# Stick-breaking value differences: row shift staged through a DRAM buffer, later subtraction, and moved PSUM evacuations

A Trainium2 kernel in Tile, reviewed for correctness before it was run.

## The reference

~~~python
import math
import jax, jax.numpy as jnp
from jax import lax
import numpy as np
D_MODEL = 1024
BATCH = 1
SEQ = 1024
DEPTH = 2
HEAD_DIM = 64
D_MIX = D_MODEL
HA = (D_MIX // 2) // (2 * HEAD_DIM)
HB = (D_MIX // 4) // HEAD_DIM
HC = (D_MIX // 4) // HEAD_DIM
WA = HA * 2 * HEAD_DIM
WB = HB * HEAD_DIM
WC = HC * HEAD_DIM
ROT_DIM = HEAD_DIM // 4
ROPE_THETA = 500000.0
Q_BLOCK = 128
LN_EPS = 1e-5
SUBLN_EPS = 1e-5
DEEPNORM_ALPHA = (2 * DEPTH) ** 0.25
DEEPNORM_BETA = (8 * DEPTH) ** -0.25
SPLIT_SIZES = (WA, WA, WA, WA, WB, WB, WB, HB, WB, WC, WC, WC, WC)
VALUE_SEGMENTS = (2, 6, 11)
D_IN = sum(SPLIT_SIZES)
SPLIT_POINTS = tuple(int(v) for v in np.cumsum(SPLIT_SIZES)[:-1])
kernel_name = 'hybrid_diff_fox_stickbreak_heads'
def _layernorm(t, g, b):
    tf = t.astype(jnp.float32)
    mu = jnp.mean(tf, -1, keepdims=True)
    var = jnp.mean(jnp.square(tf - mu), -1, keepdims=True)
    out = (tf - mu) * lax.rsqrt(var + LN_EPS) * g.astype(jnp.float32) + b.astype(jnp.float32)
    return out.astype(t.dtype)
def _rope_tables(seq):
    inv = ROPE_THETA ** (-jnp.arange(0, ROT_DIM, 2, dtype=jnp.float32) / ROT_DIM)
    ang = jnp.arange(seq, dtype=jnp.float32)[:, None] * inv[None, :]
    return jnp.cos(ang), jnp.sin(ang)
def _partial_rope(t, cos, sin):
    half = ROT_DIM // 2
    x1 = t[..., :half].astype(jnp.float32)
    x2 = t[..., half:ROT_DIM].astype(jnp.float32)
    r1 = (x1 * cos - x2 * sin).astype(t.dtype)
    r2 = (x2 * cos + x1 * sin).astype(t.dtype)
    return jnp.concatenate([r1, r2, t[..., ROT_DIM:]], axis=-1)
def _split_heads(t, n_heads):
    b_, s_, w_ = t.shape
    return t.reshape(b_, s_, n_heads, w_ // n_heads).transpose(0, 2, 1, 3)
def _to_blocks(t):
    b_, h_, s_ = t.shape[:3]
    t = t.reshape((b_, h_, s_ // Q_BLOCK, Q_BLOCK) + t.shape[3:])
    return jnp.moveaxis(t, 2, 0)
def _from_blocks(t):
    nb, b_, h_, blk, dv = t.shape
    return t.transpose(1, 0, 3, 2, 4).reshape(b_, nb * blk, h_ * dv)
def _differential_attention(q1, q2, k1, k2, v, lam):
    seq = k1.shape[2]
    kpos = jnp.arange(seq)
    starts = jnp.arange(seq // Q_BLOCK) * Q_BLOCK
    scale = HEAD_DIM ** -0.5
    def block(args):
        q1b, q2b, start = args
        qpos = start + jnp.arange(Q_BLOCK)
        causal = kpos[None, :] <= qpos[:, None]
        s1 = jnp.einsum('bhqd,bhkd->bhqk', q1b, k1).astype(jnp.float32) * scale
        s2 = jnp.einsum('bhqd,bhkd->bhqk', q2b, k2).astype(jnp.float32) * scale
        p1 = jax.nn.softmax(jnp.where(causal, s1, -jnp.inf), axis=-1)
        p2 = jax.nn.softmax(jnp.where(causal, s2, -jnp.inf), axis=-1)
        w = (p1 - lam * p2).astype(v.dtype)
        return jnp.einsum('bhqk,bhkd->bhqd', w, v)
    return lax.map(block, (_to_blocks(q1), _to_blocks(q2), starts))
def _forgetting_attention(q, k, v, cum_logf):
    seq = k.shape[2]
    kpos = jnp.arange(seq)
    starts = jnp.arange(seq // Q_BLOCK) * Q_BLOCK
    scale = HEAD_DIM ** -0.5
    def block(args):
        qb, cqb, start = args
        qpos = start + jnp.arange(Q_BLOCK)
        causal = kpos[None, :] <= qpos[:, None]
        s = jnp.einsum('bhqd,bhkd->bhqk', qb, k).astype(jnp.float32) * scale
        logits = s + cqb[..., :, None] - cum_logf[..., None, :]
        p = jax.nn.softmax(jnp.where(causal, logits, -jnp.inf), axis=-1)
        return jnp.einsum('bhqk,bhkd->bhqd', p.astype(v.dtype), v)
    return lax.map(block, (_to_blocks(q), _to_blocks(cum_logf), starts))
def _stick_breaking_attention(q, k, v):
    seq = k.shape[2]
    kpos = jnp.arange(seq)
    starts = jnp.arange(seq // Q_BLOCK) * Q_BLOCK
    scale = HEAD_DIM ** -0.5
    def block(args):
        qb, start = args
        qpos = start + jnp.arange(Q_BLOCK)
        strict = kpos[None, :] < qpos[:, None]
        z = jnp.einsum('bhqd,bhkd->bhqk', qb, k).astype(jnp.float32) * scale
        log_fail = jnp.where(strict, jax.nn.log_sigmoid(-z), 0.0)
        after = lax.cumsum(log_fail, axis=3, reverse=True) - log_fail
        weights = jnp.where(strict, jnp.exp(jax.nn.log_sigmoid(z) + after), 0.0)
        return jnp.einsum('bhqk,bhkd->bhqd', weights.astype(v.dtype), v)
    return lax.map(block, (_to_blocks(q), starts))
def setup_inputs(seed: int = 0) -> dict:
    key = jax.random.key(seed)
    ks = jax.random.split(key, 13)
    x = jax.random.normal(ks[0], (BATCH, SEQ, D_MODEL), jnp.float32)
    ln_in_g = 1.0 + 0.02 * jax.random.normal(ks[1], (D_MODEL,), jnp.float32)
    ln_in_b = 0.02 * jax.random.normal(ks[2], (D_MODEL,), jnp.float32)
    col_scale = jnp.concatenate([
        jnp.full((n,), DEEPNORM_BETA if i in VALUE_SEGMENTS else 1.0, jnp.float32)
        for i, n in enumerate(SPLIT_SIZES)])
    w_in = (jax.random.normal(ks[3], (DEPTH, D_MODEL, D_IN), jnp.float32)
            * (D_MODEL ** -0.5) * col_scale)
    b_forget = 1.0 + 0.1 * jax.random.normal(ks[4], (DEPTH, HB), jnp.float32)
    lambda_q1 = 0.1 * jax.random.normal(ks[5], (DEPTH, HEAD_DIM), jnp.float32)
    lambda_k1 = 0.1 * jax.random.normal(ks[6], (DEPTH, HEAD_DIM), jnp.float32)
    lambda_q2 = 0.1 * jax.random.normal(ks[7], (DEPTH, HEAD_DIM), jnp.float32)
    lambda_k2 = 0.1 * jax.random.normal(ks[8], (DEPTH, HEAD_DIM), jnp.float32)
    subln_g = 1.0 + 0.02 * jax.random.normal(ks[9], (DEPTH, 2 * HEAD_DIM), jnp.float32)
    w_out = (jax.random.normal(ks[10], (DEPTH, D_MIX, D_MODEL), jnp.float32)
             * (D_MIX ** -0.5) * DEEPNORM_BETA)
    ln_g = 1.0 + 0.02 * jax.random.normal(ks[11], (DEPTH, D_MODEL), jnp.float32)
    ln_b = 0.02 * jax.random.normal(ks[12], (DEPTH, D_MODEL), jnp.float32)
    return {'x': x, 'ln_in_g': ln_in_g, 'ln_in_b': ln_in_b, 'w_in': w_in,
            'b_forget': b_forget, 'lambda_q1': lambda_q1, 'lambda_k1': lambda_k1,
            'lambda_q2': lambda_q2, 'lambda_k2': lambda_k2, 'subln_g': subln_g,
            'w_out': w_out, 'ln_g': ln_g, 'ln_b': ln_b}
def reference(x, ln_in_g, ln_in_b, w_in, b_forget, lambda_q1, lambda_k1, lambda_q2,
              lambda_k2, subln_g, w_out, ln_g, ln_b):
    bsz, seq, _ = x.shape
    cos, sin = _rope_tables(seq)
    h = _layernorm(x, ln_in_g, ln_in_b)
    for layer in range(DEPTH):
        proj = jnp.einsum('bsd,de->bse', h, w_in[layer])
        (aq, ak, av, ag, bq, bk, bv, bf, bg, cq, ck, cv, cg) = jnp.split(proj, SPLIT_POINTS, axis=-1)
        qa = _partial_rope(_split_heads(aq, 2 * HA), cos, sin).reshape(bsz, HA, 2, seq, HEAD_DIM)
        ka = _partial_rope(_split_heads(ak, 2 * HA), cos, sin).reshape(bsz, HA, 2, seq, HEAD_DIM)
        va = _split_heads(av, HA)
        lam_init = 0.8 - 0.6 * math.exp(-0.3 * layer)
        lam = (jnp.exp(jnp.sum(lambda_q1[layer].astype(jnp.float32) * lambda_k1[layer].astype(jnp.float32)))
               - jnp.exp(jnp.sum(lambda_q2[layer].astype(jnp.float32) * lambda_k2[layer].astype(jnp.float32)))
               + lam_init)
        oa = _differential_attention(qa[:, :, 0], qa[:, :, 1], ka[:, :, 0], ka[:, :, 1], va, lam)
        oaf = oa.astype(jnp.float32)
        oa = (oaf * lax.rsqrt(jnp.mean(jnp.square(oaf), -1, keepdims=True) + SUBLN_EPS)
              * subln_g[layer].astype(jnp.float32) * (1.0 - lam_init)).astype(h.dtype)
        ya = _from_blocks(oa) * jax.nn.silu(ag)
        logf = jax.nn.log_sigmoid((bf + b_forget[layer]).astype(jnp.float32))
        cum_logf = jnp.cumsum(logf, axis=1).transpose(0, 2, 1)
        ob = _forgetting_attention(_split_heads(bq, HB), _split_heads(bk, HB),
                                   _split_heads(bv, HB), cum_logf)
        yb = _from_blocks(ob) * jax.nn.silu(bg)
        oc = _stick_breaking_attention(_split_heads(cq, HC), _split_heads(ck, HC), _split_heads(cv, HC))
        yc = _from_blocks(oc) * jax.nn.silu(cg)
        y = jnp.einsum('bse,ed->bsd', jnp.concatenate([ya, yb, yc], axis=-1), w_out[layer])
        h = _layernorm(DEEPNORM_ALPHA * h + y, ln_g[layer], ln_b[layer])
    return h
_drawn_inputs = setup_inputs
def setup_inputs(seed=0):
    import zlib
    import numpy as np
    out = dict(_drawn_inputs(seed))
    spreads = {}
    factors = {'b_forget': 64.0,
     'lambda_q1': 5.308,
     'lambda_q2': 3.882,
     'lambda_k2': 5.603,
     'subln_g': 8.0}
    for name, (base, spread) in spreads.items():
        noise = np.random.default_rng([zlib.crc32(name.encode()), seed]).standard_normal(out[name].shape)
        drawn = base * np.exp(spread * noise) if base else spread * noise
        out[name] = __import__('jax').numpy.asarray(drawn.astype(out[name].dtype))
    for name, factor in factors.items():
        out[name] = (out[name] * factor).astype(out[name].dtype)
    return out
~~~

## The kernel before

This version passed the check below.

~~~python
import math
from contextlib import ExitStack
import concourse.bass as bass
import concourse.tile as tile
from concourse import mybir
from concourse._compat import with_exitstack
F32 = mybir.dt.float32
F32R = mybir.dt.float32r
AF = mybir.ActivationFunctionType
ALU = mybir.AluOpType
PSUM = bass.MemoryType.PSUM
DRAM = bass.MemoryType.DRAM
P = 128
D = 1024
S = 1024
NB = S // P
NK = D // P
DEPTH = 2
HALF = 512
EPS = 1e-5
ALPHA = (2 * DEPTH) ** 0.25
QSCALE = 0.125
AQ, AK, AV, AG = 0, 512, 1024, 1536
BQ, BK, BV, BF, BG = 2048, 2304, 2560, 2816, 2820
CQ, CK, CV, CG = 3076, 3332, 3588, 3844
def f32(ap):
    return ap.bitcast(F32)
def row_pieces(n):
    cut = {640: 384, 768: 384, 896: 512, 1024: 512}.get(n, n)
    return [(0, cut)] + ([(cut, n)] if cut < n else [])
SCORE_US = [2 * sum(0.0945 if b - a == P else (b - a) / 2370 for a, b in row_pieces((i + 1) * P)) for i in range(NB)]
PACE = 8.0
LAG = (0, 1, 2, 3, 5)
ORDER = {"A": (4, 3, 2, 0, 1), "B": (4, 3, 2, 0, 1), "C": (4, 3, 2, 0, 1)}
PARTNER = list(range(8, 16)) + list(range(8)) + list(range(16, 32))
@with_exitstack
def tile_trunk(ctx, tc, x, ln_in_g, ln_in_b, w_in, b_forget, lambda_q1, lambda_k1, lambda_q2,
               lambda_k2, subln_g, w_out, ln_g, ln_b, c_ident, c_mask, c_tri, c_rope, out):
    nc = tc.nc
    const = ctx.enter_context(tc.tile_pool(name="const", bufs=1))
    sb = ctx.enter_context(tc.tile_pool(name="sb", bufs=1))
    tiny = ctx.enter_context(tc.tile_pool(name="tiny", bufs=3))
    ps = ctx.enter_context(tc.tile_pool(name="ps", bufs=1, space=PSUM))
    dr = ctx.enter_context(tc.tile_pool(name="dr", bufs=1, space=DRAM))
    bufs = {"hT": 4, "K": 4, "Q1": 8, "Q2": 4, "e": 4, "wT": 2, "v": 2, "praw": 2, "y": 2, "gate": 1,
            "ou": 2, "wraw": 3, "whi": 5, "wlo": 5, "sq": 1, "cos": 1, "sin": 1}
    pbufs = {"acc": 2, "S": 4, "T": 2}
    def big(tag, name, shape=(P, S), dt=F32):
        return sb.tile(list(shape), dt, tag=tag, name=name, bufs=bufs[tag])
    def bank(tag, name, shape=(P, HALF)):
        return ps.tile(list(shape), F32, tag=tag, name=name, bufs=pbufs[tag])
    recent = [None]
    def mm(*args, **kw):
        recent[0] = nc.tensor.matmul(*args, **kw).ins
    ident = const.tile([P, P], F32, name="ident")
    mask = const.tile([P, D + P], F32, name="mask")
    mhalf = const.tile([P, 4], F32, name="mhalf")
    h_dram = [dr.tile([S, D], F32, name=f"h_dram{l}") for l in range(DEPTH)]
    y_dram = [dr.tile([D, S], F32, name=f"y_dram{l}") for l in range(DEPTH)]
    c_dram = [dr.tile([NB * 4, P], F32, name=f"c_dram{l}") for l in range(DEPTH)]
    def pieces(n):
        return [slice(a * D // n, (a + 1) * D // n) for a in range(n)]
    def load_gb(g_row, b_row, key, n=1):
        gt, bt = big("cos", f"lng_{key}"), big("sin", f"lnb_{key}")
        for cs in pieces(n):
            nc.sync.dma_start(gt[:, cs], g_row[cs].partition_broadcast(P))
            nc.sync.dma_start(bt[:, cs], b_row[cs].partition_broadcast(P))
        return gt, bt
    def block_stats(r, key, n):
        mv = tiny.tile([P, 2], F32, tag="mv", name=f"mv_{key}")
        st = tiny.tile([P, 4, 6], F32, tag="st", name=f"st_{key}")
        for a, cs in enumerate(pieces(n)):
            nc.vector.bn_stats(st[:, a, :], r[:, cs])
        nc.vector.bn_aggr(mv, st[:, :n, :])
        rs = tiny.tile([P, 1], F32, tag="rs", name=f"rs_{key}")
        nc.gpsimd.tensor_scalar(rs, mv[:, 1:2], EPS, None, ALU.add)
        nc.gpsimd.tensor_tensor(rs, rs, mhalf[:, 0:1], ALU.pow)
        return mv, rs
    def norm_block(r, gt, bt, key, n=1, done=None):
        mv, rs = block_stats(r, key, max(n, 2))
        for cs in pieces(n):
            nc.vector.scalar_tensor_tensor(r[:, cs], r[:, cs], mv[:, 0:1], gt[:, cs], ALU.subtract, ALU.mult)
        for cs in pieces(n):
            nc.vector.scalar_tensor_tensor(r[:, cs], r[:, cs], rs, bt[:, cs], ALU.mult, ALU.add)
            if done is not None:
                done(cs)
    def new_ht(key):
        return [[big("hT", f"hT_{key}_{a}_{b}", (P, NK, HALF), F32R) for b in range(2)] for a in range(2)]
    def spread(h, blk, hts, key):
        half, c = divmod(blk, 4)
        hi, lo = hts[half]
        cols = slice(c * P, (c + 1) * P)
        for n in range(2):
            t = bank("T", f"ht_ps_{key}_{n}")
            for k in range(4):
                m = (4 * n + k) * P
                nc.tensor.transpose(out=t[:, k * P:(k + 1) * P], in_=h[:, m:m + P], identity=ident)
            t3 = t.rearrange("p (k s) -> p k s", k=4)
            hs = hi[:, 4 * n:4 * n + 4, cols]
            nc.scalar.copy(hs, t3)
            nc.vector.tensor_tensor(lo[:, 4 * n:4 * n + 4, cols], t3, f32(hs), ALU.subtract)
    def split_w(raw, shape, key, tags):
        hi, lo = big(tags[0], f"whi_{key}", shape, F32R), big(tags[1], f"wlo_{key}", shape, F32R)
        nc.scalar.copy(hi, raw)
        nc.gpsimd.tensor_tensor(lo, raw, f32(hi), ALU.subtract)
        return hi, lo
    def load_w(layer, col, n, key, tags=("whi", "wlo")):
        kn = 4 if n == P else 2
        res = []
        for k in range(0, NK, kn):
            raw = big("wraw", f"wr_{key}_{k}", (P, kn, n))
            src = w_in[layer, k * P:(k + kn) * P, col:col + n].rearrange("(k p) c -> p k c", p=P)
            nc.sync.dma_start(raw, src)
            hi, lo = split_w(raw, (P, kn, n), f"{key}_{k}", tags)
            res += [(hi[:, j, :], lo[:, j, :]) for j in range(kn)]
        return res
    def proj_cols(hts, w, evac, key):
        for half in range(2):
            hhi, hlo = hts[half]
            acc = bank("acc", f"acc_{key}_{half}")
            for k in range(NK):
                whi, wlo = w[k]
                mm(acc, lhsT=whi, rhs=hhi[:, k, :], start=k == 0, stop=False)
                mm(acc, lhsT=whi, rhs=hlo[:, k, :], start=False, stop=False)
                mm(acc, lhsT=wlo, rhs=hhi[:, k, :], start=False, stop=k == NK - 1)
                yield 0.65
            evac(half, acc)
            yield 0.0
    def proj_rows(hts, ws, n, evac, key):
        for blk in range(NB):
            hhi, hlo = hts[blk // 4]
            c = slice((blk % 4) * P, (blk % 4 + 1) * P)
            acc = bank("acc", f"acr_{key}_{blk}")
            for k in range(NK):
                whi, wlo = ws[k]
                mm(acc[:, :n], lhsT=hhi[:, k, c], rhs=whi, start=k == 0, stop=False)
                mm(acc[:, :n], lhsT=hhi[:, k, c], rhs=wlo, start=False, stop=False)
                mm(acc[:, :n], lhsT=hlo[:, k, c], rhs=whi, start=False, stop=k == NK - 1)
                yield 0.33
            evac(blk, acc)
            yield 0.0
    def split_rows(src, dst, cols, scale):
        for s in range(2):
            a, b = slice(64 * s, 64 * s + 64), slice(64 - 64 * s, 128 - 64 * s)
            hi = dst[s][a, cols]
            nc.scalar.activation(hi, src[a], AF.Copy, scale=scale)
            if scale == 1.0:
                nc.vector.tensor_tensor(dst[s][b, cols], src[a], f32(hi), ALU.subtract)
            else:
                nc.vector.scalar_tensor_tensor(dst[s][b, cols], src[a], scale, f32(hi), ALU.mult, ALU.subtract)
    def swapped(q1, key, halves):
        res = [[None, None], [None, None]]
        for half in halves:
            for s in range(2):
                q2 = big("Q2", f"Q2_{key}_{s}_{half}", (P, HALF), F32R)
                nc.sync.dma_start(f32(q2)[0:64], f32(q1[s][half])[64:128])
                nc.sync.dma_start(f32(q2)[64:128], f32(q1[s][half])[0:64])
                res[s][half] = q2
        return res
    def proj_gate(layer, hts, col, y, key):
        w = load_w(layer, col, P, f"g{key}")
        def evac(half, acc):
            cs = slice(half * HALF, (half + 1) * HALF)
            g = big("gate", f"gate_{key}_{half}", (P, HALF))
            nc.scalar.activation(g, acc, AF.Tanh, scale=0.5)
            nc.vector.scalar_tensor_tensor(g, g, 1.0, acc, ALU.add, ALU.mult)
            nc.vector.scalar_tensor_tensor(y[:, cs], y[:, cs], 0.5, g, ALU.mult, ALU.mult)
        yield from proj_cols(hts, w, evac, f"g{key}")
    def proj_v(layer, hts, col, n, key, fx=None, ws=None):
        v = big("v", f"v_{key}", (P, NB, 256))
        ws = ws or load_w(layer, col, n, f"v{key}")
        def evac(blk, acc):
            nc.scalar.copy(v[:, blk, :], acc[:, :256])
            if fx is not None:
                x_t, bias = fx
                nc.vector.tensor_tensor(x_t[:, blk * 4:blk * 4 + 4], acc[:, 256:260], bias, ALU.add)
        yield from proj_rows(hts, ws, n, evac, f"v{key}")
        return v
    def proj_heads(layer, hts, col, is_q, key, rope, done, tags):
        scale = QSCALE if is_q else 1.0
        res = [[None, None], [None, None]] if is_q else [None, None]
        def dest(half):
            if is_q:
                for s in range(2):
                    res[s][half] = big("Q1", f"Q1_{key}_{s}_{half}", (P, HALF), F32R)
                return [res[s][half] for s in range(2)], slice(0, HALF)
            if half == 0:
                for s in range(2):
                    res[s] = big("K", f"K_{key}_{s}", (P, S), F32R)
            return res, slice(half * HALF, (half + 1) * HALF)
        def evac(half, acc):
            src = acc
            if rope is not None:
                hs = slice(half * HALF, (half + 1) * HALF)
                src = big("praw", f"praw_{key}_{half}", (P, HALF))
                other = big("gate", f"xy_{key}_{half}", (P, HALF))
                nc.vector.stream_shuffle(other, acc, PARTNER)
                nc.vector.tensor_tensor(src, acc, rope[0][:, hs], ALU.mult)
                nc.vector.tensor_tensor(other, other, rope[1][:, hs], ALU.mult)
                nc.vector.tensor_tensor(src, src, other, ALU.add)
            d, cs = dest(half)
            split_rows(src, d, cs, scale)
            if half == 1:
                done(res)
        yield from proj_cols(hts, load_w(layer, col, P, key, tags=tags), evac, key)
    def scores(i, kst, q1, q2, key):
        half, rows = i // 4, slice((i % 4) * P, (i % 4 + 1) * P)
        res = []
        for a, b in row_pieces((i + 1) * P):
            sc = bank("S", f"S_{key}_{a}")
            mm(sc[:, :b - a], lhsT=q1[half][:, rows], rhs=kst[:, a:b], start=True, stop=False)
            mm(sc[:, :b - a], lhsT=q2[half][:, rows], rhs=kst[:, a:b], start=False, stop=True)
            res.append((a, b, sc[:, :b - a]))
        return res
    def neg_max(pieces, other, e, key):
        lowest = 3.0e38
        for a, b, sc in pieces:
            nm = tiny.tile([P, 1], F32, tag="nm", name=f"nm_{key}_{a}", bufs=6)
            nc.vector.tensor_tensor_reduce(e[:, a:b], sc, other[:, a:b], -1.0, lowest, ALU.add, ALU.min, nm)
            lowest = nm
        return lowest
    def transposed(w, i, key):
        n = (i + 1) * P
        wt = big("wT", f"wT_{key}")
        for a in range(0, n, HALF):
            m = min(HALF, n - a)
            t = bank("T", f"T_{key}_{a}")
            for c in range(0, m, P):
                nc.tensor.transpose(out=t[:, c:c + P], in_=w[:, a + c:a + c + P], identity=ident)
            if a == 0:
                nc.scalar.copy(wt[:, a:a + m], t[:, :m])
            else:
                nc.vector.tensor_copy(wt[:, a:a + m], t[:, :m])
        return wt
    def attn_a(layer, head, kst, q1, q2, v, vcol, y, nlam, sg):
        key = f"A{layer}{head}"
        z1 = tiny.tile([P, NB], F32, tag="z1", name=f"z1_{key}", bufs=2)
        ws, wts, ous = {}, {}, {}
        def soft(i):
            n = (i + 1) * P
            es = []
            for s in range(2):
                k2 = f"{key}_{i}_{s}"
                sc = scores(i, kst[s], q1[s], q2[s], k2)
                e = big("e", f"e_{k2}")
                nm = neg_max(sc, mask[:, D + P - n:], e, k2)
                z = z1[:, i:i + 1] if s == 0 else tiny.tile([P, 1], F32, tag="z2", name=f"z2_{k2}")
                nc.scalar.activation(e[:, :n], e[:, :n], AF.Exp, bias=nm, scale=-1.0, accum_out=z)
                es.append(e)
            c = tiny.tile([P, 1], F32, tag="c", name=f"c_{key}_{i}")
            nc.vector.reciprocal(c, z)
            nc.vector.scalar_tensor_tensor(c, c, nlam, z1[:, i:i + 1], ALU.mult, ALU.mult)
            nc.vector.scalar_tensor_tensor(es[0][:, :n], es[1][:, :n], c, es[0][:, :n], ALU.mult, ALU.add)
            ws[i] = es[0]
            return 2 * SCORE_US[i]
        def turn(i):
            wts[i] = transposed(ws.pop(i), i, f"{key}_{i}")
            return 0.11 * (i + 1)
        def mix(i):
            wt = wts.pop(i)
            o = bank("T", f"O_{key}_{i}")
            for j in range(i + 1):
                mm(o[:, :P], lhsT=wt[:, j * P:(j + 1) * P], rhs=v[:, j, vcol:vcol + P],
                                 start=j == 0, stop=j == i)
            if i % 4 == 0:
                ous[i // 4] = big("ou", f"ou_{key}_{i}", (P, 4, P))
            nc.vector.tensor_copy(ous[i // 4][:, i % 4, :], o[:, :P])
            return 0.22 * (i + 1)
        def close(i):
            if i % 4 != 3:
                return 0.0
            ou, cs = ous[i // 4], slice(i - 3, i + 1)
            t = big("sq", f"sq_{key}_{i}", (P, HALF))
            ss = tiny.tile([P, 4], F32, tag="ss", name=f"ss_{key}_{i}", bufs=2)
            rs = tiny.tile([P, 4], F32, tag="rsa", name=f"rsa_{key}_{i}", bufs=2)
            for b in range(4):
                nc.scalar.activation(t[:, b * P:(b + 1) * P], ou[:, b, :], AF.Square, scale=P ** -0.5,
                                     accum_out=ss[:, b:b + 1])
            nc.vector.scalar_tensor_tensor(rs, z1[:, cs], EPS, z1[:, cs], ALU.mult, ALU.mult)
            nc.vector.tensor_tensor(rs, rs, ss, ALU.add)
            nc.gpsimd.tensor_tensor(rs, rs, mhalf, ALU.pow)
            for b in range(4):
                nc.vector.tensor_scalar(ou[:, b, :], ou[:, b, :], rs[:, b:b + 1], None, ALU.mult)
            return 0.0
        def emit(i):
            if i % 4 != 3:
                return 0.0
            ou = ous.pop(i // 4)
            t = bank("T", f"To_{key}_{i}")
            for b in range(4):
                nc.tensor.transpose(out=t[:, b * P:(b + 1) * P], in_=ou[:, b, :], identity=ident)
            nc.vector.tensor_scalar(y[:, (i - 3) * P:(i + 1) * P], t, sg, None, ALU.mult)
            return 0.44
        return [(i, soft, turn, mix, close, emit) for i in range(NB)]
    def attn_pair(layer, kind, pair, kst, q1, q2, v, y, negc=None):
        key = f"{kind}{layer}{pair}"
        ws, wts = {}, {}
        def soft(i):
            n = (i + 1) * P
            for s in range(2):
                k2 = f"{key}_{i}_{s}"
                sc = scores(i, kst[s], q1[s], q2[s], k2)
                if kind == "B":
                    diag = negc[s][:, n - P:n]
                    nc.gpsimd.tensor_tensor(diag, diag, mask[:, D:], ALU.add)
                    w = big("e", f"e_{k2}")
                    nm = neg_max(sc, negc[s], w, k2)
                    z = tiny.tile([P, 1], F32, tag="z2", name=f"z2_{k2}")
                    nc.scalar.activation(w[:, :n], w[:, :n], AF.Exp, bias=nm, scale=-1.0, accum_out=z)
                    nc.vector.reciprocal(z, z)
                    nc.vector.tensor_scalar(w[:, :n], w[:, :n], z, None, ALU.mult)
                else:
                    w = big("e", f"f_{k2}")
                    for a, b, p in sc:
                        nc.scalar.activation(w[:, a:b], p, AF.Sigmoid, scale=-1.0)
                    fr = w[:, :n][:, ::-1]
                    nc.vector.tensor_tensor_scan(fr, fr, mask[:, :n], 0.0, ALU.mult, ALU.max)
                ws[i, s] = w
            return 2 * SCORE_US[i]
        def turn(i):
            wts[i] = [transposed(ws.pop((i, s)), i, f"{key}_{i}_{s}") for s in range(2)]
            return 0.22 * (i + 1)
        def mix(i):
            wt = wts.pop(i)
            o = bank("T", f"O_{key}_{i}")
            for j in range(i + 1):
                for s in range(2):
                    vc = (2 * pair + s) * 64
                    mm(o[64 * s:64 * s + 64, :P], lhsT=v[:, j, vc:vc + 64],
                                     rhs=wt[s][:, j * P:(j + 1) * P], start=j == 0, stop=j == i)
            yc = y[:, i * P:(i + 1) * P]
            if kind == "C":
                nc.vector.tensor_tensor(yc, yc, o[:, :P], ALU.add)
            else:
                nc.vector.tensor_copy(yc, o[:, :P])
            return 0.24 * (i + 1)
        order = range(NB) if kind == "C" else range(NB - 1, -1, -1)
        return [(i, soft, turn, mix, None, None) for i in order]
    def by_parts(layer, v, ys):
        dv = big("v", f"dv_{layer}", (P, NB, 256))
        nc.gpsimd.memset(dv[0:1, 0, :], 0.0)
        nc.sync.dma_start(dv[1:P], v[0:P - 1])
        nc.sync.dma_start(dv[0:1, 1:NB, :], v[P - 1:P, 0:NB - 1, :])
        for pair in range(2):
            cs = slice(pair * P, (pair + 1) * P)
            y = ys[f"C{pair}"] = big("y", f"y_C{layer}{pair}")
            for half in range(2):
                t = bank("T", f"vt_{layer}{pair}{half}")
                for b in range(4):
                    nc.tensor.transpose(out=t[:, b * P:(b + 1) * P], in_=v[:, 4 * half + b, cs], identity=ident)
                nc.scalar.copy(y[:, half * HALF:(half + 1) * HALF], t)
            nc.vector.tensor_tensor(dv[:, :, cs], dv[:, :, cs], v[:, :, cs], ALU.subtract)
        return dv
    def layer_scalars(layer):
        lam_init = 0.8 - 0.6 * math.exp(-0.3 * layer)
        ex = []
        for n, (a, b) in enumerate(((lambda_q1, lambda_k1), (lambda_q2, lambda_k2))):
            lt = big("gate", f"lt_{layer}{n}", (P, 2, 64))
            nc.sync.dma_start(lt[:, 0, :], a[layer].partition_broadcast(P))
            nc.sync.dma_start(lt[:, 1, :], b[layer].partition_broadcast(P))
            d = tiny.tile([P, 1], F32, tag="ld", name=f"ld_{layer}{n}", bufs=2)
            nc.vector.tensor_tensor_reduce(lt[:, 0, :], lt[:, 0, :], lt[:, 1, :], 1.0, 0.0, ALU.mult, ALU.add, d)
            nc.scalar.activation(d, d, AF.Exp)
            ex.append(d)
        nlam = tiny.tile([P, 1], F32, tag="nlam", name=f"nlam_{layer}", bufs=2)
        nc.vector.scalar_tensor_tensor(nlam, ex[1], -lam_init, ex[0], ALU.add, ALU.subtract)
        sg = tiny.tile([P, 1], F32, tag="sg", name=f"sg_{layer}", bufs=2)
        nc.sync.dma_start(sg, subln_g[layer].unsqueeze(1))
        nc.vector.tensor_scalar(sg, sg, 1.0 - lam_init, None, ALU.mult)
        bias = tiny.tile([P, 4], F32, tag="bf", name=f"bf_{layer}", bufs=2)
        nc.sync.dma_start(bias, b_forget[layer].partition_broadcast(P))
        return nlam, sg, bias
    def forget(layer, xt):
        n = NB * 4
        def t(nm):
            return tiny.tile([P, n], F32, tag=f"fg{nm}", name=f"fg{nm}_{layer}", bufs=1)
        a, u, w, d = t("a"), t("u"), t("w"), t("d")
        tri = big("gate", f"tri_{layer}", (P, 2, P))
        nc.sync.dma_start(tri, c_tri)
        nc.vector.scalar_tensor_tensor(a, xt, -1.0, xt, ALU.mult, ALU.max)
        nc.scalar.activation(u, a, AF.Exp, scale=-1.0)
        nc.vector.tensor_scalar(w, u, 1.0, None, ALU.add)
        nc.vector.scalar_tensor_tensor(d, w, -1.0, u, ALU.add, ALU.subtract)
        nc.vector.reciprocal(a, w)
        nc.vector.tensor_tensor(d, d, a, ALU.mult)
        nc.scalar.activation(w, w, AF.Ln)
        nc.vector.tensor_tensor(w, w, d, ALU.subtract)
        nc.vector.scalar_tensor_tensor(xt, xt, 0.0, w, ALU.min, ALU.subtract)
        c = bank("T", f"cps_{layer}")
        mm(c[:, :n], lhsT=tri[:, 0, :], rhs=xt, start=True, stop=False)
        for b in range(1, NB):
            mm(c[:, 4 * b:n], lhsT=tri[:, 1, :], rhs=xt[:, :n - 4 * b], start=False, stop=b == NB - 1)
        nc.vector.tensor_scalar(u, c[:, :n], -1.0, None, ALU.mult)
        ct = bank("T", f"ctp_{layer}")
        nc.tensor.transpose(out=ct[:n, :P], in_=u, identity=ident)
        cs = big("gate", f"cs_{layer}", (n, P))
        nc.vector.tensor_copy(cs, ct[:n, :P])
        nc.sync.dma_start(c_dram[layer], cs)
        negc = []
        cv = c_dram[layer].rearrange("(b h) s -> h b s", h=4)
        pair = big("v", f"negc_{layer}", (P, 2, NB, P))
        for hh, m in enumerate((big("cos", f"negc_{layer}0", (P, NB, P)), big("sin", f"negc_{layer}1", (P, NB, P)),
                                pair[:, 0], pair[:, 1])):
            nc.sync.dma_start(m, cv[hh].partition_broadcast(P))
            negc.append(m.rearrange("p b s -> p (b s)"))
        return negc
    OUT_ORDER = (6, 7, 0, 1, 2, 3, 4, 5)
    def load_wout(layer):
        halves = []
        def take(tag):
            name = f"wo_{layer}_{len(halves)}"
            size = {"K": 2, "v": 4}.get(tag, 1)
            t = big(tag, name, (P, size, HALF), F32R)
            halves.extend(t[:, m, :] for m in range(size))
        for tag, count in (("K", 2), ("Q1", 4), ("praw", 2), ("ou", 2), ("Q1", 4), ("Q2", 4), ("K", 2), ("v", 2)):
            for _ in range(count):
                take(tag)
        res = {}
        for n, e in enumerate(OUT_ORDER):
            his, los = halves[4 * n:4 * n + 2], halves[4 * n + 2:4 * n + 4]
            for a in range(2):
                raw = big("wraw", f"wor_{layer}_{e}_{a}", (P, HALF))
                nc.sync.dma_start(raw, w_out[layer, e * P:(e + 1) * P, a * HALF:(a + 1) * HALF])
                nc.scalar.copy(his[a], raw)
                nc.vector.tensor_tensor(los[a], raw, f32(his[a]), ALU.subtract)
            res[e] = list(zip(his, los))
        return res
    def out_block(layer, blk, wo, ylast, key, final):
        rows = slice(blk * P, (blk + 1) * P)
        yhi, ylo = big("e", f"yhi_{key}", (P, NK, P), F32R), big("e", f"ylo_{key}", (P, NK, P), F32R)
        for e0, en in ((6, 2), (0, 4), (4, 1)):
            raw = big("wraw", f"yr_{key}_{e0}", (P, en, P))
            nc.sync.dma_start(raw, y_dram[layer][e0 * P:(e0 + en) * P, rows].rearrange("(k p) s -> p k s", p=P))
            nc.scalar.copy(yhi[:, e0:e0 + en, :], raw)
            nc.gpsimd.tensor_tensor(ylo[:, e0:e0 + en, :], raw, f32(yhi[:, e0:e0 + en, :]), ALU.subtract)
        r = big("y", f"r_{key}")
        nc.sync.dma_start(r, h_dram[layer][rows, :])
        cuts = [(0, HALF), (HALF, D)] if not final else [(0, HALF), (HALF, HALF + 256), (HALF + 256, D)]
        for a, (c0, c1) in enumerate(cuts):
            acc = bank("S", f"aco_{key}_{a}")[:, :c1 - c0]
            for n, e in enumerate(OUT_ORDER):
                whi, wlo = (t[:, c0 % HALF:c0 % HALF + c1 - c0] for t in wo[e][c0 // HALF])
                if e == 5:
                    yh, yl = ylast[0][:, rows], ylast[1][:, rows]
                else:
                    yh, yl = yhi[:, e, :], ylo[:, e, :]
                mm(acc, lhsT=yh, rhs=whi, start=n == 0, stop=False)
                mm(acc, lhsT=yh, rhs=wlo, start=False, stop=False)
                mm(acc, lhsT=yl, rhs=whi, start=False, stop=n == NK - 1)
                if (a, n) == (1, 1):
                    yield
            nc.vector.scalar_tensor_tensor(r[:, c0:c1], r[:, c0:c1], ALPHA, acc, ALU.mult, ALU.add)
        return r
    nc.vector.memset(mhalf, -0.5)
    hts = new_ht("0")
    xs = [big("e" if blk < 4 else "K", f"x_{blk}") for blk in range(NB)]
    for cs in pieces(2):
        nc.sync.dma_start(xs[0][:, cs], x[0, 0:P, cs])
    gt, bt = load_gb(ln_in_g, ln_in_b, "in", 2)
    nc.sync.dma_start(ident, c_ident)
    wv0 = None
    for blk in range(NB):
        rows = slice(blk * P, (blk + 1) * P)
        if blk:
            nc.sync.dma_start(xs[blk], x[0, rows, :])
        if blk == 1:
            wv0 = load_w(0, CV, 256, "vC00")
        norm_block(xs[blk], gt, bt, f"in{blk}", 2 if blk == 0 else 1)
        spread(xs[blk], blk, hts, f"in{blk}")
        nc.sync.dma_start(h_dram[0][rows, :], xs[blk])
    nc.sync.dma_start(mask, c_mask)
    COLS = {"q": {"C": CQ, "A": AQ, "B": BQ}, "k": {"C": CK, "A": AK, "B": BK}, "g": {"C": CG, "A": AG, "B": BG}}
    EBASE = {"A": 0, "B": 4, "C": 6}
    START = ("vC0", "qC0", "kC0")
    FOLLOW = {"C0": ("qC1", "kC1", "vA0"), "C1": ("qA0", "kA0", "gC0"), "A0": ("qA1", "kA1", "vA2", "gC1"),
              "A1": ("qA2", "kA2", "gA0"), "A2": ("qA3", "kA3", "vB0", "gA1"), "A3": ("qB0", "kB0", "gA2"),
              "B0": ("qB1", "gA3", "kB1"), "B1": ("gB0", "gB1")}
    waiting = []
    def flush():
        while waiting:
            with tc.issue_after(recent[0]):
                spread(*waiting.pop())
    def finish(work):
        while True:
            try:
                next(work)
            except StopIteration as stop:
                return stop.value
    for layer in range(DEPTH):
        got, vs, ys, extra = {}, {}, {}, {}
        def project(step, tags=("whi", "wlo")):
            op, kind, n = step[0], step[1], int(step[2])
            u = step[1:]
            key = f"{op}{kind}{layer}{n}"
            if op in "qk":
                def done(res):
                    got[step] = res
                    if op == "q":
                        got["2" + u] = swapped(res, key, (1, 0) if kind == "B" else (0, 1))
                yield from proj_heads(layer, hts, COLS[op][kind] + P * n, op == "q", key,
                                      extra["rope"] if kind == "A" else None, done, tags)
            elif op == "v":
                col, width = {"C": (CV, 256), "A": (AV + P * n, 256), "B": (BV, 260)}[kind]
                fx = None
                if kind == "B":
                    xt = tiny.tile([P, NB * 4], F32, tag="fx", name=f"fx_{layer}", bufs=1)
                    fx = (xt, extra["bias"])
                vs[u] = vs[f"{kind}{n + 1}"] = yield from proj_v(
                    layer, hts, col, width, key, fx, wv0 if layer == 0 and kind == "C" else None)
                if kind == "B":
                    extra["negc"] = forget(layer, xt)
                elif kind == "C":
                    vs["C0"] = vs["C1"] = by_parts(layer, vs[u], ys)
            else:
                y = ys.pop(u)
                yield from proj_gate(layer, hts, COLS["g"][kind] + P * n, y, key)
                if u != "B1":
                    e = EBASE[kind] + n
                    nc.sync.dma_start(y_dram[layer][e * P:(e + 1) * P, :], y)
                    return
                extra["ylast"] = yl = (big("wT", f"ylhi_{layer}", (P, S), F32R), big("wT", f"yllo_{layer}", (P, S), F32R))
                for a in range(2):
                    cs = slice(a * HALF, (a + 1) * HALF)
                    nc.scalar.copy(yl[0][:, cs], y[:, cs])
                    nc.vector.tensor_tensor(yl[1][:, cs], y[:, cs], f32(yl[0][:, cs]), ALU.subtract)
        if layer == 0:
            first = [project("vC0"), project("qC0", ("Q2", "Q2")), project("kC0", ("ou", "praw"))]
            for n, amount in ((0, 4), (1, 1), (2, 1), (0, 4), (1, 1), (2, 1)):
                for _ in range(amount * (NK + 1)):
                    next(first[n])
            for work in first:
                finish(work)
        else:
            for step in START:
                for n, _ in enumerate(project(step)):
                    if n == 20:
                        flush()
        extra["rope"] = []
        for n, tag in enumerate(("cos", "sin")):
            t = big(tag, f"{tag}_{layer}")
            nc.sync.dma_start(t, c_rope[n])
            extra["rope"].append(t)
        nlam, sg, extra["bias"] = layer_scalars(layer)
        pipe, cursor, finished = [], 0, {}
        def advance():
            nonlocal cursor
            cost = 0.0
            for stage in ORDER[pipe[min(cursor, len(pipe) - 1)][0][0]]:
                lag = LAG[stage]
                at = cursor - lag
                if 0 <= at < len(pipe):
                    u, blk = pipe[at]
                    if blk[1 + stage] is not None:
                        cost += blk[1 + stage](blk[0])
                    if stage == len(LAG) - 1:
                        finished[u] = finished.get(u, 0) + 1
            cursor += 1
            return cost + PACE
        for u, steps in FOLLOW.items():
            kind, m = u[0], int(u[1])
            key = f"{kind}{layer}{m}"
            q1, kst, q2 = got.pop("q" + u), got.pop("k" + u), got.pop("2" + u)
            y = ys[u] if kind == "C" else big("y", f"y_{key}")
            ys[u] = y
            if kind == "A":
                blocks = attn_a(layer, m, kst, q1, q2, vs[u], (m % 2) * P, y, nlam, sg)
            else:
                blocks = attn_pair(layer, kind, m, kst, q1, q2, vs[u], y,
                                   extra["negc"][2 * m:2 * m + 2] if kind == "B" else None)
            pipe += [(u, blk) for blk in blocks]
            fill_all = sum({"v": 21.0}.get(st[0], 10.4) for st in steps)
            attn_all = NB * PACE + 2 * sum(SCORE_US) + (0.33 if kind == "A" else 0.46) * 36
            filled = attended = 0.0
            for step in steps:
                if step[0] == "g":
                    while finished.get(step[1:], 0) < NB:
                        attended += advance()
                for cost in project(step):
                    filled += cost
                    while cursor < len(pipe) and attended / attn_all < filled / fill_all:
                        attended += advance()
            while cursor < len(pipe):
                advance()
        ylast = extra["ylast"]
        gt, bt = load_gb(ln_g[layer], ln_b[layer], f"l{layer}")
        wo = load_wout(layer)
        last = layer == DEPTH - 1
        nxt = None if last else new_ht(str(layer + 1))
        for blk in range(NB):
            key = f"o{layer}{blk}"
            final = last and blk == NB - 1
            work = out_block(layer, blk, wo, ylast, key, final)
            next(work)
            flush()
            r = finish(work)
            rows = slice(blk * P, (blk + 1) * P)
            if last:
                norm_block(r, gt, bt, key, 4 if final else 1,
                           lambda cs: nc.sync.dma_start(out[0, rows, cs], r[:, cs]))
            else:
                norm_block(r, gt, bt, key)
                waiting.append((r, blk, nxt, key))
                nc.sync.dma_start(h_dram[layer + 1][rows, :], r)
        hts = nxt
_INS = ["x", "ln_in_g", "ln_in_b", "w_in", "b_forget", "lambda_q1", "lambda_k1", "lambda_q2",
        "lambda_k2", "subln_g", "w_out", "ln_g", "ln_b"]
def _constants():
    import numpy as np
    ident = np.eye(P, dtype=np.float32)
    qi, ki = np.arange(P)[:, None], np.arange(P)[None, :]
    inv = np.float32(500000.0) ** (-np.arange(0, 16, 2, dtype=np.float32) / np.float32(16))
    ang = (np.arange(S, dtype=np.float32)[:, None] * inv[None, :].astype(np.float32)).astype(np.float32)
    cos, sin = np.cos(ang).T.astype(np.float32), np.sin(ang).T.astype(np.float32)
    return {
        "c_ident": ident,
        "c_mask": np.concatenate([ident[:, ::-1], np.zeros((P, D - P), np.float32),
                                  np.where(ki <= qi, 0.0, -1e30).astype(np.float32)], axis=1),
        "c_tri": np.stack([(qi <= ki).astype(np.float32), np.ones((P, P), np.float32)], axis=1),
        "c_rope": np.stack([np.concatenate([cos, cos, np.ones((48, S), np.float32)] * 2),
                            np.concatenate([-sin, sin, np.zeros((48, S), np.float32)] * 2)]),
    }
def kernel(**inputs):
    import numpy as np
    import concourse.bacc as bacc
    from concourse.bass_utils import run_bass_kernel_spmd
    nc = bacc.Bacc("TRN2", target_bir_lowering=False, num_devices=1)
    arrays, args = {}, []
    for name, a in [(n, inputs[n]) for n in _INS] + list(_constants().items()):
        a = np.ascontiguousarray(a)
        arrays[f"in_{name}_dram"] = a
        args.append(nc.dram_tensor(f"in_{name}_dram", a.shape, mybir.dt.from_np(a.dtype), kind="ExternalInput").ap())
    args.append(nc.dram_tensor("out_dram", (1, S, D), F32, kind="ExternalOutput").ap())
    with tile.TileContext(nc) as tc:
        tile_trunk(tc, *args)
    r = run_bass_kernel_spmd(nc, [arrays], core_ids=[0])
    return r.results[0]["out_dram"]
~~~

## The change

The stick-breaking heads need each value row's predecessor minus the row itself. The shifted copy is now made by writing `v` to a DRAM buffer one row down, below a zero row prepared at start-up, and reading it back at the original offset with all 128 partitions in each transfer. The subtraction is emitted after the first query and key projections, so VectorE does not sit waiting for the round trip. All transposed-weight evacuations of those heads move to ScalarE to relieve VectorE.

~~~diff
--- before.py
+++ after.py
@@ -56,8 +56,9 @@
     mask = const.tile([P, D + P], F32, name="mask")
     mhalf = const.tile([P, 4], F32, name="mhalf")
     h_dram = [dr.tile([S, D], F32, name=f"h_dram{l}") for l in range(DEPTH)]
     y_dram = [dr.tile([D, S], F32, name=f"y_dram{l}") for l in range(DEPTH)]
+    v_dram = [dr.tile([S + 1, 256], F32, name=f"v_dram{l}") for l in range(DEPTH)]
     c_dram = [dr.tile([NB * 4, P], F32, name=f"c_dram{l}") for l in range(DEPTH)]
     def pieces(n):
         return [slice(a * D // n, (a + 1) * D // n) for a in range(n)]
     def load_gb(g_row, b_row, key, n=1):
@@ -226,9 +227,9 @@
             m = min(HALF, n - a)
             t = bank("T", f"T_{key}_{a}")
             for c in range(0, m, P):
                 nc.tensor.transpose(out=t[:, c:c + P], in_=w[:, a + c:a + c + P], identity=ident)
-            if a == 0:
+            if a == 0 or "C" in key:
                 nc.scalar.copy(wt[:, a:a + m], t[:, :m])
             else:
                 nc.vector.tensor_copy(wt[:, a:a + m], t[:, :m])
         return wt
@@ -335,22 +336,25 @@
                 nc.vector.tensor_copy(yc, o[:, :P])
             return 0.24 * (i + 1)
         order = range(NB) if kind == "C" else range(NB - 1, -1, -1)
         return [(i, soft, turn, mix, None, None) for i in order]
-    def by_parts(layer, v, ys):
+    def by_parts(layer, v, ys, extra):
         dv = big("v", f"dv_{layer}", (P, NB, 256))
-        nc.gpsimd.memset(dv[0:1, 0, :], 0.0)
-        nc.sync.dma_start(dv[1:P], v[0:P - 1])
-        nc.sync.dma_start(dv[0:1, 1:NB, :], v[P - 1:P, 0:NB - 1, :])
+        nc.sync.dma_start(v_dram[layer][1:S + 1, :].rearrange("(b p) c -> p b c", p=P), v)
+        nc.sync.dma_start(dv, v_dram[layer][0:S, :].rearrange("(b p) c -> p b c", p=P))
         for pair in range(2):
             cs = slice(pair * P, (pair + 1) * P)
             y = ys[f"C{pair}"] = big("y", f"y_C{layer}{pair}")
             for half in range(2):
                 t = bank("T", f"vt_{layer}{pair}{half}")
                 for b in range(4):
                     nc.tensor.transpose(out=t[:, b * P:(b + 1) * P], in_=v[:, 4 * half + b, cs], identity=ident)
                 nc.scalar.copy(y[:, half * HALF:(half + 1) * HALF], t)
-            nc.vector.tensor_tensor(dv[:, :, cs], dv[:, :, cs], v[:, :, cs], ALU.subtract)
+        def differences():
+            for pair in range(2):
+                cs = slice(pair * P, (pair + 1) * P)
+                nc.vector.tensor_tensor(dv[:, :, cs], dv[:, :, cs], v[:, :, cs], ALU.subtract)
+        extra["differences"] = differences
         return dv
     def layer_scalars(layer):
         lam_init = 0.8 - 0.6 * math.exp(-0.3 * layer)
         ex = []
@@ -451,8 +455,12 @@
                     yield
             nc.vector.scalar_tensor_tensor(r[:, c0:c1], r[:, c0:c1], ALPHA, acc, ALU.mult, ALU.add)
         return r
     nc.vector.memset(mhalf, -0.5)
+    zrow = tiny.tile([2, 128], F32, name="zrow", bufs=1)
+    nc.gpsimd.memset(zrow, 0.0)
+    for l in range(DEPTH):
+        nc.sync.dma_start(v_dram[l][0, :].rearrange("(a c) -> a c", a=2), zrow)
     hts = new_ht("0")
     xs = [big("e" if blk < 4 else "K", f"x_{blk}") for blk in range(NB)]
     for cs in pieces(2):
         nc.sync.dma_start(xs[0][:, cs], x[0, 0:P, cs])
@@ -509,9 +517,9 @@
                     layer, hts, col, width, key, fx, wv0 if layer == 0 and kind == "C" else None)
                 if kind == "B":
                     extra["negc"] = forget(layer, xt)
                 elif kind == "C":
-                    vs["C0"] = vs["C1"] = by_parts(layer, vs[u], ys)
+                    vs["C0"] = vs["C1"] = by_parts(layer, vs[u], ys, extra)
             else:
                 y = ys.pop(u)
                 yield from proj_gate(layer, hts, COLS["g"][kind] + P * n, y, key)
                 if u != "B1":
@@ -559,8 +567,10 @@
         for u, steps in FOLLOW.items():
             kind, m = u[0], int(u[1])
             key = f"{kind}{layer}{m}"
             q1, kst, q2 = got.pop("q" + u), got.pop("k" + u), got.pop("2" + u)
+            if u == "C0":
+                extra["differences"]()
             y = ys[u] if kind == "C" else big("y", f"y_{key}")
             ys[u] = y
             if kind == "A":
                 blocks = attn_a(layer, m, kst, q1, q2, vs[u], (m % 2) * P, y, nlam, sg)
~~~

## The check

The check is the build for the chip, then a run in the instruction-level simulator with its race detector on. The run must end, and the outputs must be finite and agree with the reference within bounds. The ways it can end:

A. it passes
B. a data race: two accesses to the same memory (SBUF, PSUM or DRAM) that nothing orders, a PSUM bank conflict among them
C. a semaphore race: a wait that different increments can meet, or an increment or clear that is not ordered with a wait and can change what the wait sees
D. deadlock or hang: instructions wait on each other for ever, whether the build finds the cycle, the simulator stops, or the run times out
E. NaN or inf turns up in an output or on the way
F. wrong values: finite, but they differ from the reference by more than the check allows
G. a read of memory that was never written or still holds another tile's data, or an access out of bounds
H. the build refuses the kernel: no space, an operand or instruction that the hardware rules do not allow, or a check of the builder such as low-precision accumulation
I. the chip stops the program with an error

## The review, before the run

**Shift arithmetic.** The write puts value row r at `v_dram` row r+1, through `v_dram[layer][1:S + 1, :]` with "(b p) c -> p b c". The read takes rows 0..S-1, so `dv[p, b]` receives row 128b+p, which is value row 128b+p-1. For p=0, b=1 this is row 128, holding value row 127, as the old cross-block DMA gave. For p=b=0 it is the zero row. Both sides are [128, 8, 256] F32 with a contiguous last dimension. Row 1024 is written and never read; every row that is read has been written.

**Order through DRAM.** Three accesses touch each `v_dram[l]`: the `zrow` write, the `v` write and the read into `dv`. The two writes are disjoint (elements 0..255 and 256 onward). The read overlaps both, so it must wait for both completions. The same queue alone would not order them; the Trainium skill's DMA page says only a completion semaphore does. These are pool tiles, like `y_dram` and `h_dram`, whose write-then-read pattern on `nc.sync` already passed, so the tracker supplies those waits.

**Two DRAM tiles live at once.** Both `v_dram` tiles are written at start-up; the question is whether they share memory. `h_dram` answers this. `h_dram[1]` is written for block 0 of layer 0 while `h_dram[0]` still has rows to be read, under the same naming and `bufs=1`. `v_dram` follows the same pattern, so its two tiles do not share memory either.

**`v` slots.** Tag "v" has two. `v_vC…` holds one and `dv` the other until `differences()` runs. The next "v" tile is vA0, emitted inside the C0 step of `FOLLOW`, after `extra["differences"]()`. The slot of `v` is released after its transposes, the DMA to DRAM and both subtractions, and none of these needs vA0. In layer 0 the interleaved start takes 72 yields from vC0 and 18 each from qC0 and kC0; `finish` then runs `by_parts` before `FOLLOW`. In layer 1 `by_parts` ends the vC0 step. The closure exists in both layers.

**Use of `dv`.** The first reader is `mix` for C0, reached only through `advance()`, which is emitted after `differences()`. C1 uses the same finished tile. The subtraction runs once per layer, and its two column slices cover all 256 columns.

**`y` seed.** It is still transposed from unshifted `v`, and `differences` changes only `dv`. The two "y" slots and the `flush` at n == 20 are unchanged.

**Evacuation.** `"C" in key` matches only the C heads; A and B keys contain no C. ScalarE copying an F32 PSUM bank to F32 SBUF is what the `a == 0` piece already does. "T" bank reuse follows tracked accesses, so no new bank conflict appears.

**Zero row.** `zrow` is [2, 128], fully set by `nc.gpsimd.memset(zrow, 0.0)`. `v_dram[l][0, :]` becomes 256 elements, split as (2, 128), so the shapes match. Integer indexing of a DRAM tile's leading dimension is new here, though `cv[hh]` does the same on a view.

**SBUF space: the least trusted place.** The `sb` tags add up to about 203,168 bytes per partition: hT 65,536; K, Q1, e and v 16,384 each; whi and wlo 10,400 each; the rest smaller. Constants take about 5,136. The old tiny tiles take about 1.2 KB unpadded, or about 2 KB if padded to 32 bytes. That is roughly 210,300 of about 208 KiB, the usable size on the skill's SBUF page. `zrow` adds 512 and fits; 64-byte padding throughout would still leave several hundred bytes. The allocator's exact padding is not visible in the code.

**Operands and numerics.** The subtractions have both SBUF inputs starting at partition 0, with the same in-place form as before. Shifted values are byte copies, so results should be unchanged.

Chances: A 92%, B 2%, C 0.5%, D 1.5%, E 0.5%, F 1%, G 0.5%, H 2%, I 0%.

Forecast: A

## The result

The version passed the check. It also gave the right result on a Trainium2 chip.

## Which parts matter

Each of these was run through the same check:

- the change without its part at lines 455 to 455 (from `hts = new_ht("0")`) of the kernel before: produced NaN or inf ("NonfiniteError: v_dram0_76 has 256 nan elements, 0.09765625%")

## Why

The shift rests on two matching offsets. The write `v_dram[layer][1:S + 1, :].rearrange("(b p) c -> p b c", p=P)` puts value row r at buffer row r+1. The read `v_dram[layer][0:S, :]` fetches buffer row 128b+p into `dv[p, b]`, which is value row 128b+p-1. Block boundaries need no special case: `dv[0, 1]` gets buffer row 128, which is value row 127. Had the read used `1:S + 1`, `dv` would have equalled `v` and every difference would have been zero, a finite wrong answer (not run).

Only buffer row 0 lies outside that write. It is filled by `nc.gpsimd.memset(zrow, 0.0)` and the `nc.sync.dma_start` of `zrow` into `v_dram[l][0, :]`. The run without the part placed at `hts = new_ht("0")` decides that this is needed. It reported "v_dram0_76 has 256 nan elements, 0.09765625%".

The 256 elements are exactly one row. The percentage equals 256 of 1024 × 256, the size of the read view; of the whole 1025-row tile it would be about 0.09756%. This suggests that the read into `dv` raised the report, though the message does not say so.

The read overlaps both the zero-row write and the 1024-row write. All three transfers are issued from `nc.sync`, but the Trainium skill's page "DMA: Bandwidth & Descriptors" says that the same queue does not order a read after a write; the completion semaphore does. `v_dram` is a tile of the pool `dr`, so dependency tracking supplies the waits, as it does for `y_dram` and `h_dram`. The pass with the race detector on agrees. Staging through memory that is not tracked would have lost those waits (not run).

The late subtraction is safe because of where it stands. `extra["differences"]()` comes after the C0 projections and before the C0 blocks join `pipe`, so no `mix` that reads `dv` precedes it in the code. The `mix` stage has lag 2, so the third `advance()` emits the first one; placed after that call, at least one mix would have come before it in the code and used the shifted values unsubtracted (not run).

The same place protects the two slots of tag "v". In code order, `v` and `dv` take both slots, the subtraction reads them, and vA0 asks for the next slot later, inside the C0 step. The release of `v` waits for its transposes, the DMA to DRAM and the subtraction, and none of these waits for vA0. With the subtraction emitted after vA0, vA0 would want a slot whose last reader came later in the code; the outcome of that is not run.

The test `if a == 0 or "C" in key:` sends more PSUM pieces to ScalarE. It is the copy already used for the first piece, F32 to F32, and the bank accesses stay tracked.

SBUF space was tight: roughly 210,300 of about 212,800 bytes before `zrow` by the review's count. The build accepted it, so it fits.

Only the zero-row part was removed in a run. The evidence does not show what the late subtraction, the ScalarE copies or the DRAM round trip each contribute, and no timing is shown.

## On a chip

The version also gave the right result on a Trainium2 chip, so the pass was borne out there; how many runs were made is not stated. The simulator's NaN fill exposed the missing zero row, but nothing shown says what unwritten DRAM would hold on a chip, so the same omission need not show itself there in the same way.

## The review in hindsight

The forecast was right. The deciding step was to follow the offsets to the one row that the large write does not cover, "For p=b=0 it is the zero row", together with "every row that is read has been written". The run without the zero row confirms that this row carries the weight.

The review also named the right ordering hazard, a read that overlaps two earlier writes, and closed it with the existing DRAM tiles. Its argument from the use of `h_dram`, that the two `v_dram` tiles do not share memory, was sound.

It put the least trust in SBUF space and added up the tags, leaving only the padding open; the build settled that.

One gap is real but small. It checked that the zero row was written but did not say what its absence would do, although it is the only new initialisation in the change.

## What to carry to other kernels

When a shifted copy is staged through a buffer, list the elements that the read covers and the main write does not, and find the line that fills them; here one row of 256 elements separated a pass from NaN. For a DRAM round trip, look for tracked accesses or a completion wait between write and read, since the skill page says that a shared DMA queue does not order them. When a computation is emitted later, check in code order that it still precedes its first consumer and the next request for any slot whose release depends on it.
